# A change to a kernel

A Trainium2 kernel in raw Bass. Each change is traced through the code before it is run; then its result is given, and at the end why.

## The inputs

From the reference program:

~~~python
D_MODEL = 1024
BATCH = 1
SEQ = 512
DEPTH = 2
CHUNK = 64
Q_BLOCK = 128
N_HEADS = 8
QK_NOPE_DIM = 128
QK_ROPE_DIM = 64
V_HEAD_DIM = 128
Q_LORA_RANK = 512
KV_LORA_RANK = 256
ROPE_THETA = 10000.0
MAX_POS_OFFSET = 16384
CONV_WIDTH = 3
D_FF = ((8 * D_MODEL // 3 + 255) // 256) * 256
RMS_EPS = 1e-6
N_MLA_LAYERS = (DEPTH + 1) // 2
N_CONV_LAYERS = DEPTH // 2
MLA_IN_DIM = Q_LORA_RANK + KV_LORA_RANK + QK_ROPE_DIM
kernel_name = "hybrid_mla_shortconv_swiglu_trunk"
_drawn_inputs = setup_inputs
def setup_inputs(seed: int = 0) -> dict:
    key = jax.random.key(seed)
    ks = jax.random.split(key, 24)
    def w(k, shape, fan_in):
        return jax.random.normal(k, shape, jnp.float32) * (fan_in ** -0.5)
    def gain(k, shape):
        return 1.0 + 0.05 * jax.random.normal(k, shape, jnp.float32)
    x = jax.random.normal(ks[0], (BATCH, SEQ, D_MODEL), jnp.float32)
    offset = jax.random.randint(ks[1], (BATCH, 1), 0, MAX_POS_OFFSET, dtype=jnp.int32)
    positions = (offset + jnp.arange(SEQ, dtype=jnp.int32)[None, :]).astype(jnp.int32)
    L_a, L_b = N_MLA_LAYERS, N_CONV_LAYERS
    return {
        "x": x,
        "positions": positions,
        "mla_norm": gain(ks[2], (L_a, D_MODEL)),
        "mla_w_in": w(ks[3], (L_a, D_MODEL, MLA_IN_DIM), D_MODEL),
        "mla_g_cq": gain(ks[4], (L_a, Q_LORA_RANK)),
        "mla_g_ckv": gain(ks[5], (L_a, KV_LORA_RANK)),
        "mla_w_uq": w(ks[6], (L_a, Q_LORA_RANK, N_HEADS * (QK_NOPE_DIM + QK_ROPE_DIM)), Q_LORA_RANK),
        "mla_w_ukv": w(ks[7], (L_a, KV_LORA_RANK, N_HEADS * (QK_NOPE_DIM + V_HEAD_DIM)), KV_LORA_RANK),
        "mla_w_o": w(ks[8], (L_a, N_HEADS * V_HEAD_DIM, D_MODEL), N_HEADS * V_HEAD_DIM),
        "conv_norm": gain(ks[9], (L_b, D_MODEL)),
        "conv_w_in": w(ks[10], (L_b, D_MODEL, 3 * D_MODEL), D_MODEL),
        "conv_w": w(ks[11], (L_b, CONV_WIDTH, D_MODEL), CONV_WIDTH),
        "conv_w_out": w(ks[12], (L_b, D_MODEL, D_MODEL), D_MODEL),
        "ffn_norm": gain(ks[13], (DEPTH, D_MODEL)),
        "ffn_w_gate": w(ks[14], (DEPTH, D_MODEL, D_FF), D_MODEL),
        "ffn_w_up": w(ks[15], (DEPTH, D_MODEL, D_FF), D_MODEL),
        "ffn_w_down": w(ks[16], (DEPTH, D_FF, D_MODEL), D_FF),
        "final_norm": gain(ks[17], (D_MODEL,)),
    }
def setup_inputs(seed=0):
    import zlib
    import numpy as np
    out = dict(_drawn_inputs(seed))
    spreads = {}
    factors = {'mla_norm': 3.256,
     'mla_g_cq': 5.611,
     'mla_g_ckv': 3.639,
     'ffn_norm': 3.196,
     'conv_norm': 4.398}
    for name, (base, spread) in spreads.items():
        noise = np.random.default_rng([zlib.crc32(name.encode()), seed]).standard_normal(out[name].shape)
        drawn = base * np.exp(spread * noise) if base else spread * noise
        out[name] = __import__('jax').numpy.asarray(drawn.astype(out[name].dtype))
    for name, factor in factors.items():
        out[name] = (out[name] * factor).astype(out[name].dtype)
    return out
~~~

## The kernel

This version passes the check below. Parts that the changes do not touch are left out, as marked.

~~~python
from collections import Counter
from contextlib import ExitStack, contextmanager
import math
import numpy as np
import concourse.bass as bass
from concourse import mybir
F32 = mybir.dt.float32
F32R = mybir.dt.float32r
I32 = mybir.dt.int32
ALU = mybir.AluOpType
ACT = mybir.ActivationFunctionType
AX_X = mybir.AxisListType.X
ds = bass.ds
P = 128
SEQ = 512
TOK = SEQ // P
D = 1024
KD = D // P
HEADS, NOPE, ROPE, VDIM = 8, 128, 64, 128
QRANK, KVRANK = 512, 256
KQ, KKV = QRANK // P, KVRANK // P
D_FF = (8 * D // 3 + 255) // 256 * 256
KF = D_FF // P
CONV = 3
EPS = 1e-6
SCALE = 1.0 / math.sqrt(NOPE + ROPE)
HALF = ROPE // 2
SLOT = KD * 2 * P
PAIRS = HEADS // 2
DOWN_K = [range(0, 8), range(8, 16), range(16, KF)]
UQ_N = KQ * 2 * (NOPE + ROPE)
UKV_N = KKV * 2 * (NOPE + VDIM)
KR_N = KD * 2 * ROPE
DOWN_N = [len(ks) * 2 * P for ks in DOWN_K]
DOWN_AHEAD = (DOWN_N * 3)[2:8]
VEC_ROWS = [("mla_norm", KD), ("mla_g_cq", KQ), ("mla_g_ckv", KKV), ("ffn_norm0", KD), ("conv_norm", KD),
            ("ffn_norm1", KD), ("final_norm", KD), ("conv_w", CONV * KD)]
VEC = {}
for _name, _rows in VEC_ROWS:
    VEC[_name] = sum(r for _, r in VEC_ROWS[:len(VEC)])
N_VEC = sum(r for _, r in VEC_ROWS)
FREQ, SIGN, HALF_PI, HEAD_MASK = N_VEC, N_VEC + 1, N_VEC + 2, N_VEC + 3
N_COLS = N_VEC + 5
PT_STEP = 3 * P
QN, QR = 0, 2 * SEQ
KN = QR + SEQ
VV = KN + 2 * SEQ
PT = [VV + TOK * 2 * VDIM, VV + TOK * 2 * VDIM + TOK * PT_STEP + P]
OO = PT[1] + TOK * PT_STEP + P
CKV = OO + (HEADS - KKV) * SEQ
MASK_Q = OO + HEADS * SEQ
MASK_K = MASK_Q + P
assert MASK_K + P <= KF * SEQ
PI_BELOW = 3.1415925
ROUND = 1.5 * 2.0 ** 23
FIRST_K = 4
FIRST_N = FIRST_K * 2 * P
WARM_UP = 20
MASKED = -float(2.0 ** 93)
Q_BANKS, K_BANKS, V_BANKS, TURNED, HEAD_BANKS = (4, 5, 6), (1, 2), (4, 5), ((7, 0, 7, 0), (7, 0, 6, 0)), (3, 7)
W_O_BANKS, DOWN_BANKS, CONV_OUT_BANKS = ((4, 5), (2, 6)), ((4, 5), (6, 7)), ((0, 1), (2, 3))
ROUND_USES = dict(b0=6, b1=3, b2=3, b3=3, b4=2, b5=2, b6=2, b7=4)
PROB = [[h * 1280 + x for x in (0, 128, 384, 768)] for h in range(2)]
def two_pi_parts():
    rest, parts = 2 * math.pi, []
    for _ in range(2):
        exponent = math.floor(math.log2(rest))
        unit = 2.0 ** (exponent - 11)
        parts.append(math.floor(rest / unit) * unit)
        rest -= parts[-1]
    return parts + [rest]
class Tally:
    def __init__(self):
        self.base, self.here, self.per, self.i = Counter(), Counter(), {}, None
    def add(self, name, k=1):
        self.here[name] += k
        return self.now(name)
    def now(self, name):
        n = self.base[name] + self.here[name]
        per = self.per.get(name, 0)
        return n if self.i is None or not per else self.i * per + n
    @contextmanager
    def loop(self, engine, rounds, **per):
# ... lines 84 to 89 left out
        self.here, self.per, self.i = Counter(), {}, None
def wait(engine, semaphore, count):
    if not (isinstance(count, int) and count == 0):
        engine.wait_ge(semaphore, count)
def turned_view(t, h, qi):
    c0 = PT[h] + qi * P
    return t[:, c0:c0 + TOK * PT_STEP].rearrange("p (j c) -> p j c", j=TOK)[:, 0:qi + 1, 0:P]
def build(nc, xt, positions, vectors, weights_in, out):
    with ExitStack() as ctx:
        def sb(name, cols, dt=F32):
            return ctx.enter_context(nc.sbuf_tensor(name, [P, cols], dt))
        def sem(name):
            return ctx.enter_context(nc.semaphore(name))
        xT = sb("xT", KD * SEQ)
        a_hi, a_lo = sb("a_hi", KD * SEQ, F32R), sb("a_lo", KD * SEQ, F32R)
        mid_hi, mid_lo = sb("mid_hi", KF * SEQ, F32R), sb("mid_lo", KF * SEQ, F32R)
        raw = [sb(f"raw{s}", SLOT) for s in range(2)]
        w_hi = [sb(f"w_hi{s}", SLOT, F32R) for s in range(2)]
        w_lo = [sb(f"w_lo{s}", SLOT, F32R) for s in range(2)]
        work = sb("work", 6 * SEQ)
        cos, sin = sb("cos", SEQ), sb("sin", SEQ)
        rstd = sb("rstd", SEQ)
        acc = sb("acc", SEQ)
        sq = sb("sq", SEQ)
        ident, ones = sb("ident", P), sb("ones", P)
        vec = sb("vec", N_COLS)
        row_max, exp_bias, row_sum, row_inv = (sb(n, 8) for n in ("row_max", "exp_bias", "row_sum", "row_inv"))
        token_rms = sb("token_rms", TOK)
        query_scale = sb("query_scale", TOK)
        eps = sb("eps", 1)
        bank = [ctx.enter_context(nc.psum_tensor(f"bank{b}", [P, SEQ], F32)) for b in range(8)]
        A, MID = (a_hi, a_lo), (mid_hi, mid_lo)
        LATENT = tuple(t[:, CKV:CKV + KKV * SEQ] for t in MID)
        HEAD_OUT = tuple(t[:, OO:OO + HEADS * SEQ] for t in MID)
        def tile(t, m, n=SEQ):
            return t[:, m * SEQ:m * SEQ + n]
        x_squares = [acc[:, :]] + [tile(work, m) for m in range(6)] + [sq[:, :]]
        def gain(name, m):
            return vec[:, ds(m + VEC[name], 1)] if not isinstance(m, int) else vec[:, VEC[name] + m:VEC[name] + m + 1]
        SWAPPED = ((slice(0, ROPE), slice(ROPE, P)), (slice(ROPE, P), slice(0, ROPE)))
        def tap(t, m):
            return vec[:, VEC["conv_w"] + t * KD + m:VEC["conv_w"] + t * KD + m + 1]
        def turned_bank(h, qi):
            return bank[TURNED[h][qi]][:, 0:(qi + 1) * P].rearrange("p (j c) -> p j c", c=P)
        x_loaded = [sem(f"x_loaded{m}") for m in range(KD)]
        positions_loaded, vectors_loaded = sem("positions_loaded"), sem("vectors_loaded")
        raw_loaded = [sem(f"raw_loaded{s}") for s in range(2)]
        first_loaded, first_hi, first_split = (sem(n) for n in ("first_loaded", "first_hi", "first_split"))
        hi_split = [sem(f"hi_split{s}") for s in range(2)]
        w_split = [sem(f"w_split{s}") for s in range(2)]
        chunk_done = [sem(f"chunk_done{s}") for s in range(2)]
        drained = [sem(f"drained{b}") for b in range(8)]
        operand_ready = sem("operand_ready")
        hi_taken = sem("hi_taken")
        x_squared = sem("x_squared")
        squared = sem("squared")
        taps_started = sem("taps_started")
        x_squares_added = sem("x_squares_added")
        query_squares_added = sem("query_squares_added")
        squares_added = sem("squares_added")
        stat_summed = sem("stat_summed")
        latent_scaled = sem("latent_scaled")
        key_rotated = sem("key_rotated")
        key_rest, key_ready = sem("key_rest"), sem("key_ready")
# ... lines 154 to 156 left out
        rms_spread = sem("rms_spread")
        rms_done = sem("rms_done")
        silu_done = sem("silu_done")
        angles_ready, trig_done = sem("angles_ready"), sem("trig_done")
        masks_made, ones_made, ident_made = sem("masks_made"), sem("ones_made"), sem("ident_made")
# ... lines 162 to 176 left out
        def _(sp):
            T = Tally()
            def load_x(m):
                sp.dma_start(tile(xT, m), xt[m * P:(m + 1) * P, :]).then_inc(x_loaded[m], 16)
            def load(s, c, n=SLOT):
                wait(sp, w_split[s], T.add(f"slot{s}") - 1)
                sp.dma_start(raw[s][:, 0:n].rearrange("p (o n) -> p o n", o=1),
                             weights_in[ds(c, 1), :, 0:n].rearrange("o p n -> p o n")).then_inc(raw_loaded[s], 16)
            def loads(c0, rounds, sizes):
                per = len(sizes)
                with T.loop(sp, rounds, slot0=per // 2, slot1=per // 2) as i:
                    for k, n in enumerate(sizes):
                        load(k % 2, i * per + (c0 + k), n)
                return c0 + rounds * per
            sp.dma_start(vec[:, :], vectors).then_inc(vectors_loaded, 16)
            sp.dma_start(raw[0][:, 0:FIRST_N], weights_in[0, :, 0:FIRST_N]).then_inc(first_loaded, 16)
            load_x(0)
            load_x(1)
            T.add("slot0")
            sp.dma_start(raw[0][:, FIRST_N:], weights_in[0, :, FIRST_N:]).then_inc(raw_loaded[0], 16)
            for m in range(2, KD):
                load_x(m)
            for c, n in enumerate([SLOT, SLOT, SLOT, KR_N, UKV_N, UQ_N]):
                if c > 0:
                    load(c % 2, c, n)
            c = loads(6, PAIRS - 1, [UQ_N, UKV_N])
            c = loads(c, 2, [SLOT] * 2)
            for layer in range(2):
                c = loads(c, KF // 2, [SLOT] * 2)
                c = loads(c, 2, DOWN_N * 2)
                if layer == 0:
                    c = loads(c, 8, [SLOT] * 2)
            for m in range(KD):
                sp.wait_ge(y_ready, m + 1)
                sp.dma_start(out[m * P:(m + 1) * P, :], tile(xT, m)).then_inc(out_stored, 16)
            sp.wait_ge(out_stored, 16 * KD)
        @block.gpsimd
        def _(pool):
            pool.dma_start(sin[:, :].bitcast(I32), positions.partition_broadcast(P)).then_inc(positions_loaded, 16)
            n = [0]
            def do(instruction):
                instruction.then_inc(own, 1)
                n[0] += 1
                pool.wait_ge(own, n[0])
            for m in range(1, KD):
                pool.wait_ge(x_squared, m + 1)
                add = pool.tensor_tensor(acc[:, :], acc[:, :], x_squares[m], ALU.add)
                if m < KD - 1:
                    do(add)
                else:
                    add.then_inc(x_squares_added, 1)
            do(pool.memset(ident[:, :], 0.0))
            pool.affine_select(out=ident[:, :], in_=ident[:, :], compare_op=ALU.not_equal, fill=1.0, base=0,
                               pattern=[[-1, P]], channel_multiplier=1).then_inc(ident_made, 1)
            for m in range(1, KQ):
                pool.wait_ge(squared, KKV + m + 1)
                if m > 1:
                    pool.wait_ge(query_squares_added, m - 1)
                pool.tensor_tensor(acc[:, :], acc[:, :], sq[:, :], ALU.add).then_inc(query_squares_added, 1)
            key, turned_key, part = tile(work, 0), tile(work, 1), tile(work, 2)
            pool.wait_ge(trig_done, 3)
            pool.wait_ge(drained[0], 2)
            do(pool.tensor_tensor(turned_key, key, cos[:, :], ALU.mult))
            for to, of in SWAPPED:
                do(pool.tensor_tensor(part[to, :], key[of, :], sin[of, :], ALU.mult))
            pool.tensor_tensor(turned_key, turned_key, part, ALU.add).then_inc(key_rotated, 1)
            def split(s, n=SLOT):
                pool.wait_ge(hi_split[s], T.add(f"slot{s}"))
                pool.tensor_tensor(w_lo[s][:, 0:n], raw[s][:, 0:n], w_hi[s][:, 0:n], ALU.subtract).then_inc(w_split[s], 1)
            T = Tally()
            T.add("slot0", 3)
            T.add("slot1", 3)
            split(0, UQ_N)
            with T.loop(pool, PAIRS - 1, slot0=1, slot1=1):
# ... lines 251 to 254 left out
        def _(pe):
            T = Tally()
            def open_bank(b):
                wait(pe, drained[b], T.add(f"b{b}") - 1)
            def taken(b):
                pe.wait_ge(drained[b], T.now(f"b{b}"))
            def product(o, lhs, rhs, start, stop):
                pe.matmul(o, lhs[0], rhs[0], start=start, stop=False, skip_group_check=True)
                pe.matmul(o, lhs[0], rhs[1], start=False, stop=False, skip_group_check=True)
                return pe.matmul(o, lhs[1], rhs[0], start=False, stop=stop, skip_group_check=True)
            def slot(s, c0):
                return w_hi[s][:, c0:c0 + P], w_lo[s][:, c0:c0 + P]
            def operand(buf, k):
                return tile(buf[0], k), tile(buf[1], k)
            def chunk(s, banks, buf, ks=range(KD), first=True, last=True, ready=None, n0=0):
                pe.wait_ge(w_split[s], T.add(f"slot{s}"))
                if first:
                    for b in banks:
                        open_bank(b)
                k_tiles(s, banks, buf, ks, first, last, ready, n0).then_inc(chunk_done[s], 1)
            def k_tiles(s, banks, buf, ks, first, last, ready=None, n0=0):
                for n, k in enumerate(ks):
                    if ready is not None:
                        pe.wait_ge(operand_ready, ready + k + 1)
                    for m, b in enumerate(banks):
                        mm = product(bank[b][:, :], slot(s, ((n0 + n) * len(banks) + m) * P), operand(buf, k),
                                     first and n == 0, last and n == len(ks) - 1)
                return mm
            def stat(b, tiles):
                if tiles:
                    pe.wait_ge(squares_added, T.add("added", tiles))
                open_bank(b)
                pe.matmul(bank[b][:, :], ones[:, :], acc[:, :], start=True, stop=True).then_inc(stat_summed, 1)
            def token_stat(b):
                open_bank(b)
                for j in range(TOK):
                    mm = pe.matmul(bank[b][:, j:j + 1], acc[:, j * P:(j + 1) * P], ones[:, 0:1], start=True, stop=True)
                mm.then_inc(stat_summed, 1)
            def spread(b, diagonals):
                open_bank(b)
                for j in range(TOK):
                    pe.wait_ge(token_scales, T.add("scales"))
                    mm = pe.matmul(bank[b][:, j * P:(j + 1) * P], ones[:, :], diagonals[:, j * P:(j + 1) * P], start=True, stop=True)
                mm.then_inc(rms_spread, 1)
            pe.wait_ge(ones_made, 1)
            for _ in range(WARM_UP):
                pe.matmul(bank[7][:, 0:P], ones[:, :], ones[:, :], start=True, stop=True)
            pe.wait_ge(first_split, 1)
            k_tiles(0, [0, 1], A, range(FIRST_K), True, False, 0)
            chunk(0, [0, 1], A, range(FIRST_K, KD), False, True, 0, n0=FIRST_K)
            T.add("b0")
            T.add("b1")
            pe.wait_ge(x_squares_added, 1)
            stat(7, 0)
            chunk(1, [2, 3], A)
            pe.wait_ge(w_split[0], T.add("slot0"))
            open_bank(4)
            open_bank(5)
            k_tiles(0, [4, 5], A, range(KD // 2), True, False)
            pe.wait_ge(squares_added, T.add("added", KKV - 1))
            token_stat(6)
            k_tiles(0, [4, 5], A, range(KD // 2, KD), False, True, n0=KD // 2).then_inc(chunk_done[0], 1)
            spread(7, sq)
            chunk(1, [0], A)
            made = KD
            def key(s, h):
# ... lines 321 to 324 left out
                if h == 1:
                    mm.then_inc(keys_done, 1)
            def query(s, m, ready=None):
                b = Q_BANKS[m]
                open_bank(b)
                for k in range(KQ):
                    if ready is not None:
                        pe.wait_ge(operand_ready, ready + k + 1)
                    mm = product(bank[b][:, :], slot(s, (k * 3 + m) * P), operand(A, k), k == 0, k == KQ - 1)
                if m == 2:
                    mm.then_inc(rotary_done, 1)
                if m == 1:
                    mm.then_inc(chunk_done[s], 1)
# ... lines 338 to 347 left out
            def scores():
                queries = [T.now("b4") - 1, T.now("b5") - 1]
                pe.wait_ge(rope_ready, T.add("rope"))
                for h in range(2):
# ... lines 352 to 355 left out
                    for qi in range(TOK):
                        L = (qi + 1) * P
# ... lines 358 to 454 left out
            def ffn(made):
                chunk(0, [0, 1], A, ready=made)
                stat(4, KD)
                chunk(1, [2, 3], A)
                with T.loop(pe, KF // 2 - 1, slot0=1, slot1=1, b0=1, b1=1, b2=1, b3=1):
                    chunk(0, [0, 1], A)
                    chunk(1, [2, 3], A)
                made += KD
                with T.loop(pe, 2, slot0=3, slot1=3, b4=1, b5=1, b6=1, b7=1):
                    for c in range(6):
                        banks, ks = DOWN_BANKS[c // 3], DOWN_K[c % 3]
                        if c % 3 < 2:
                            chunk(c % 2, banks, MID, ks, c % 3 == 0, False, ready=made if c < 3 else None)
                        else:
                            pe.wait_ge(w_split[c % 2], T.add(f"slot{c % 2}"))
                            for m, b in enumerate(banks):
                                for n, k in enumerate(ks):
                                    if c < 3 and m == 0:
                                        pe.wait_ge(operand_ready, made + k + 1)
                                    mm = product(bank[b][:, :], slot(c % 2, (n * 2 + m) * P), operand(MID, k), False, k == KF - 1)
                                mm.then_inc((tile_summed, chunk_done[c % 2])[m], 1)
                return made + KF
            made = ffn(made)
# ... lines 478 to 489 left out
            spread(1, work)
        @block.scalar
        def _(act):
            T = Tally()
            def split(s, n=SLOT):
                k = T.add(f"slot{s}")
                act.wait_ge(raw_loaded[s], k * 16)
                wait(act, chunk_done[s], k - 1)
                act.activation(w_hi[s][:, 0:n], raw[s][:, 0:n], ACT.Copy).then_inc(hi_split[s], 1)
            def rms(b, width):
                act.wait_ge(stat_summed, T.add("stat"))
                act.activation(bank[b][:, :], bank[b][:, :], ACT.Sqrt, bias=eps[:, 0:1], scale=1.0 / width).then_inc(rms_done, 1)
            def token_rms_of(b, width):
                act.wait_ge(stat_summed, T.add("stat"))
                act.activation(token_rms[:, :], bank[b][:, 0:TOK], ACT.Sqrt, bias=eps[:, 0:1], scale=1.0 / width).then_inc(drained[b], 1)
            def take(dst, src, scale=1.0):
                act.activation(dst, src, ACT.Copy, scale=scale).then_inc(hi_taken, 1)
            def square(src, dst, ring):
                if ring:
                    wait(act, squares_added, max(0, T.add("added") - ring))
                act.activation(dst, src, ACT.Square).then_inc(squared, 1)
            def banks_used(uses):
                for b, n in uses.items():
                    T.add(b, n)
            def square_drained(b, src, dst, ring):
                act.wait_ge(drained[b], T.add(f"b{b}"))
                square(src, dst, ring)
            def take_x(ms):
                for m in ms:
                    act.wait_ge(x_loaded[m], 16)
                    take(tile(a_hi, m), tile(xT, m), gain("mla_norm", m))
                    act.activation(x_squares[m], tile(xT, m), ACT.Square).then_inc(x_squared, 1)
            act.wait_ge(first_loaded, 16)
            act.activation(w_hi[0][:, 0:FIRST_N], raw[0][:, 0:FIRST_N], ACT.Copy).then_inc(first_hi, 1)
            act.wait_ge(vectors_loaded, 16)
            take_x(range(2))
            T.add("slot0")
            act.wait_ge(raw_loaded[0], 16)
            act.activation(w_hi[0][:, FIRST_N:], raw[0][:, FIRST_N:], ACT.Copy).then_inc(hi_split[0], 1)
            take_x(range(2, KD))
            split(1)
            act.wait_ge(ones_made, 1)
            rms(7, D)
            split(0)
            square_drained(0, tile(work, KQ), acc[:, :], 0)
            square_drained(1, tile(work, KQ + 1), sq[:, :], 1)
            split(1, KR_N)
            act.wait_ge(angles_ready, 1)
            act.activation(sin[:, :], cos[:, :], ACT.Sin, scale=vec[:, SIGN:SIGN + 1]).then_inc(trig_done, 1)
            act.activation(cos[:, :], cos[:, :], ACT.Abs).then_inc(trig_done, 1)
            act.wait_ge(trig_done, 2)
            act.activation(cos[:, :], cos[:, :], ACT.Sin, bias=vec[:, HALF_PI:HALF_PI + 1], scale=-1.0).then_inc(trig_done, 1)
            token_rms_of(6, KVRANK)
            square_drained(2, work[:, 0:SEQ], acc[:, :], 0)
            act.wait_ge(rms_spread, 1)
            square_drained(3, tile(work, 1), sq[:, :], 0)
            act.wait_ge(latent_scaled, 1)
            take(tile(LATENT[0], 0), tile(work, KQ))
            T.add("b7")
            act.wait_ge(drained[7], T.add("b7"))
            take(tile(LATENT[0], 1), tile(work, KQ + 1))
            split(0, UKV_N)
            for m in (2, 3):
                act.wait_ge(query_squares_added, m - 1)
                square_drained(2 + m, tile(work, m), sq[:, :], 0)
            split(1, UQ_N)
            act.wait_ge(chunk_done[1], T.now("slot1") - 1)
            for m in range(KQ):
                take(tile(a_hi, m), tile(work, m), gain("mla_g_cq", m))
            banks_used(dict(b0=1, b6=1))
            def keys():
                act.wait_ge(keys_done, T.add("keys"))
                for h, b in enumerate(K_BANKS):
                    take(tile(mid_hi[:, KN:], h), bank[b][:, :])
            def queries(s):
                act.wait_ge(chunk_done[s], T.now(f"slot{s}"))
                for h in range(2):
                    take(tile(mid_hi[:, QN:], h), bank[Q_BANKS[h]][:, :])
            def values(s):
                act.wait_ge(chunk_done[s], T.now(f"slot{s}"))
                for h, b in enumerate(V_BANKS):
                    take(tile(mid_hi[:, VV:], h), bank[b][:, :])
            def exps(h):
                for qi in range(TOK):
                    act.wait_ge(max_ready, T.add("max"))
                    k, L = h * TOK + qi, (qi + 1) * P
                    act.activation(work[:, PROB[h][qi]:PROB[h][qi] + L], bank[qi][:, 0:L], ACT.Exp, bias=exp_bias[:, k:k + 1],
                                   scale=query_scale[:, qi:qi + 1], accum_out=row_sum[:, k:k + 1]).then_inc(drained[qi], 1)
            def normalised(h):
                for qi in range(TOK):
                    act.wait_ge(inverse_ready, T.add("inverse"))
                    k, pr = h * TOK + qi, work[:, PROB[h][qi]:PROB[h][qi] + (qi + 1) * P]
                    act.activation(pr, pr, ACT.Copy, scale=row_inv[:, k:k + 1]).then_inc(probs_ready, 1)
            def turned(h, tiles):
                for qi in tiles:
                    act.wait_ge(probs_turned, T.add("turned"))
                    take(turned_view(mid_hi, h, qi), turned_bank(h, qi))
            def rotary_queries():
                act.wait_ge(rotated, T.add("rotated"))
                for h in range(2):
                    take(tile(MID[h][:, QR:], 0), tile(work, 5))
# ... lines 591 to 635 left out
            def silus():
                act.wait_ge(drained[1], T.add("b1"))
                for b in range(2):
                    act.activation(tile(work, 2 + b), tile(work, b), ACT.Silu).then_inc(silu_done, 1)
            def ffn(last):
                split(0)
                rms(4, D)
                silus()
                split(1)
                with T.loop(act, KF // 2 - 1, slot0=1, slot1=1, b1=1):
                    split(0)
                    silus()
                    split(1)
                banks_used(dict(b0=KF // 2, b2=KF // 2, b3=KF // 2, b4=1))
                residuals(DOWN_BANKS, 3, DOWN_AHEAD, last)
# ... lines 651 to 666 left out
        def _(v):
            T = Tally()
            def do(instruction):
                instruction.then_inc(step, 1)
                T.add("step")
            def settle():
                v.wait_ge(step, T.now("step"))
            def drain(b, instruction):
                instruction.then_inc(drained[b], 1)
                T.add(f"b{b}")
            def ready(instruction):
                instruction.then_inc(operand_ready, 1)
                T.add("operand")
            def all_ready():
                v.wait_ge(operand_ready, T.now("operand"))
            def landed(*banks):
                for b in banks:
                    v.wait_ge(drained[b], T.now(f"b{b}"))
            def done(s):
                v.wait_ge(chunk_done[s], T.now(f"slot{s}"))
            def split(s, n=SLOT):
                v.wait_ge(hi_split[s], T.add(f"slot{s}"))
                v.tensor_tensor(w_lo[s][:, 0:n], raw[s][:, 0:n], w_hi[s][:, 0:n], ALU.subtract).then_inc(w_split[s], 1)
            def at(t, m):
                return t[:, ds(m * SEQ, SEQ)]
            def normed(name, ms):
                for m in ms:
                    do(v.tensor_scalar(at(a_hi, m), at(xT, m), gain(name, m), None, ALU.mult))
# ... lines 695 to 698 left out
            def clear_acc():
                wait(v, squares_added, T.now("added"))
                do(v.memset(acc[:, :], 0.0))
                settle()
            def add_squares(buffers):
                for buf in buffers:
                    wait(v, squares_added, T.now("added"))
                    v.wait_ge(squared, T.add("squared"))
                    T.add("added")
                    v.tensor_tensor(acc[:, :], acc[:, :], buf, ALU.add).then_inc(squares_added, 1)
            def inverse_rms(b):
                v.wait_ge(rms_done, T.add("rms"))
                drain(b, v.reciprocal(rstd[:, :], bank[b][:, :]))
                landed(b)
            def scaled(m, b):
                drain(b, v.tensor_tensor(tile(work, m), bank[b][:, :], rstd[:, :], ALU.mult))
            def taken():
                v.wait_ge(hi_taken, T.add("taken"))
            def lo(dst, src, hi):
                return v.tensor_tensor(dst, src, hi, ALU.subtract)
            def rotate(dst, tmp, src, b=None):
                do(v.tensor_tensor(dst, src, cos[:, :], ALU.mult))
                for to, of in SWAPPED:
# ... lines 722 to 729 left out
                T.add("rotated")
            def diagonals(dst):
                do(v.reciprocal(query_scale[:, :], token_rms[:, :]))
                settle()
                for j in range(TOK):
                    v.tensor_scalar(dst[:, j * P:(j + 1) * P], ident[:, :], query_scale[:, j:j + 1], None, ALU.mult).then_inc(token_scales, 1)
            v.memset(eps[:, :], EPS)
            v.memset(ones[:, :], 1.0).then_inc(ones_made, 1)
            mask_q, mask_k = (mid_hi[:, c:c + P].bitcast(F32) for c in (MASK_Q, MASK_K))
            v.memset(mask_q[:, 0:P // 2], 1.0)
            v.memset(mask_q[:, P // 2:P], 0.0)
            v.memset(mask_k[:, 0:P // 2], 0.0)
            v.memset(mask_k[:, P // 2:P], MASKED).then_inc(masks_made, 1)
            v.wait_ge(vectors_loaded, 16)
            for m in range(KD):
                if m == 0:
                    v.wait_ge(first_hi, 1)
                    v.tensor_tensor(w_lo[0][:, 0:FIRST_N], raw[0][:, 0:FIRST_N], w_hi[0][:, 0:FIRST_N], ALU.subtract).then_inc(first_split, 1)
                taken()
                ready(v.scalar_tensor_tensor(tile(a_lo, m), tile(xT, m), gain("mla_norm", m), tile(a_hi, m).bitcast(F32),
                                             ALU.mult, ALU.subtract))
                if m == 2:
                    v.wait_ge(hi_split[0], T.add("slot0"))
                    v.tensor_tensor(w_lo[0][:, FIRST_N:], raw[0][:, FIRST_N:], w_hi[0][:, FIRST_N:], ALU.subtract).then_inc(w_split[0], 1)
            split(1)
            angle, turns = cos[:, :], sin[:, :]
            v.wait_ge(positions_loaded, 16)
            do(v.tensor_copy(angle, turns.bitcast(I32)))
            settle()
            do(v.tensor_scalar(angle, angle, vec[:, FREQ:FREQ + 1], None, ALU.mult))
            settle()
            for unit in (2048.0, 1.0):
                do(v.tensor_scalar(turns, angle, 1.0 / (2 * math.pi * unit), ROUND, ALU.mult, ALU.add))
                settle()
                do(v.tensor_scalar(turns, turns, ROUND, None, ALU.subtract))
                settle()
                for part in two_pi_parts():
                    do(v.scalar_tensor_tensor(angle, turns, -part * unit, angle, ALU.mult, ALU.add))
                    settle()
            v.tensor_scalar(angle, angle, PI_BELOW, -PI_BELOW, ALU.min, ALU.max).then_inc(angles_ready, 1)
            split(0)
            inverse_rms(7)
            scaled(4, 0)
            scaled(5, 1)
            T.add("squared")
            add_squares([sq[:, :]])
            done(1)
            scaled(0, 2)
            scaled(1, 3)
            v.wait_ge(ident_made, 1)
            v.wait_ge(drained[6], T.add("b6"))
            diagonals(sq)
            split(1, KR_N)
            v.wait_ge(rms_spread, 1)
            for t in range(KKV):
                c = tile(work, KQ + t)
                ins = v.scalar_tensor_tensor(c, c, gain("mla_g_ckv", t), bank[7][:, :], ALU.mult, ALU.mult)
                if t == 0:
                    ins.then_inc(latent_scaled, 1)
                else:
# ... lines 790 to 803 left out
            def keys():
                for h, b in enumerate(K_BANKS):
                    taken()
                    drain(b, lo(tile(mid_lo[:, KN:], h), bank[b][:, :], tile(mid_hi[:, KN:], h)))
            def queries():
                for h in range(2):
                    b = Q_BANKS[h]
                    taken()
                    drain(b, lo(tile(mid_lo[:, QN:], h), bank[b][:, :], tile(mid_hi[:, QN:], h)))
            def rotate_queries():
                v.wait_ge(rotary_done, T.add("rope"))
                rotate(tile(work, 5), sq[:, :], bank[Q_BANKS[2]][:, :], b=Q_BANKS[2])
# ... lines 816 to 828 left out
            def values():
                for h, b in enumerate(V_BANKS):
                    taken()
                    drain(b, lo(tile(mid_lo[:, VV:], h), bank[b][:, :], tile(mid_hi[:, VV:], h)))
# ... lines 833 to 840 left out
            def inverse_sums(h):
                for qi in range(TOK):
                    k = h * TOK + qi
                    v.wait_ge(drained[qi], T.add(f"b{qi}"))
                    v.reciprocal(row_inv[:, k:k + 1], row_sum[:, k:k + 1]).then_inc(inverse_ready, 1)
            def turned(h, tiles):
                for qi in tiles:
                    taken()
                    drain(TURNED[h][qi], lo(turned_view(mid_lo, h, qi), turned_bank(h, qi), turned_view(mid_hi, h, qi)))
# ... lines 850 to 864 left out
            def rotary_key():
                taken()
                lo(tile(work, 2), tile(work, 1), tile(a_hi, KQ + KKV)).then_inc(key_rest, 1)
# ... lines 868 to 900 left out
            def add_result(b, m):
                drain(b, v.tensor_tensor(at(xT, m), bank[b][:, :], at(xT, m), ALU.add))
            def next_operands(banks, ms, name):
                landed(*banks)
                if name:
                    normed(name, ms)
                add_squares([tile(work, 4), tile(work, 5)])
# ... lines 908 to 942 left out
            def ffn(name):
                ffn_round(0, first=True)
                with T.loop(v, KF // 2 - 1, slot0=1, slot1=1, b0=1, b1=1, b2=1, b3=1, step=4, silu=2, operand=2) as i:
                    ffn_round(i * 2 + 2)
                def down_round(m, last):
                    for c in range(6):
                        if c % 3 == 2:
                            pair = c // 3
                            banks, ms = DOWN_BANKS[pair], [m + (2 * pair + k) for k in range(2)]
                            v.wait_ge(tile_summed, T.add("summed"))
                            add_result(banks[0], ms[0])
                            done(c % 2)
                            add_result(banks[1], ms[1])
                            next_operands(banks, ms, name)
                        if not (last and c >= 4):
                            split(c % 2, DOWN_AHEAD[c])
                if name:
                    with T.loop(v, 2, slot0=3, slot1=3, summed=2, b4=1, b5=1, b6=1, b7=1, step=4, squared=4, added=4, operand=4) as i:
                        down_round(i * 4, False)
                else:
                    down_round(0, False)
                    down_round(4, True)
# ... lines 965 to 1008 left out
                inner_operands(m, 0)
                split(c % 2)
            conv_out()
            ffn(None)
            v.wait_ge(drained[0], T.add("b0"))
            diagonals(work)
            v.wait_ge(rms_spread, 2)
            for m in range(KD):
                v.scalar_tensor_tensor(tile(xT, m), tile(xT, m), gain("final_norm", m), bank[1][:, :], ALU.mult, ALU.mult).then_inc(y_ready, 1)
def columns(w, cols):
    return w.reshape(-1, P, w.shape[1])[:, :, cols].transpose(1, 0, 2).reshape(P, -1)
def weight_stream(w):
    def span(c0, n=2 * P):
        return list(range(c0, c0 + n))
# ... lines 1023 to 1028 left out
    def pair(weight, h, parts):
        return columns(weight, [c for at, n in parts for g in (h, h + 1) for c in span(g * sum(n for _, n in parts) + at, n)])
# ... lines 1031 to 1050 left out
def kernel(**inputs):
# ... lines 1052 to 1056 left out
    for c, chunk in enumerate(chunks):
# ... lines 1058 to 1060 left out
    freq = np.float32(1) / np.power(10000.0, np.arange(0, ROPE, 2) / ROPE).astype(np.float32)
    constants = np.stack([np.tile(freq, P // HALF), np.repeat([1, -1], P // 2), np.full(P, math.pi / 2),
                          np.tile(np.repeat([1, 0], HALF), 2), np.tile(np.repeat([0, 1], HALF), 2)])
    constants = constants.astype(np.float32)
    vectors = np.concatenate([r.reshape(-1, P) for r in rows] + [constants]).T
    arrays = {
        "xt": np.ascontiguousarray(w["x"][0].T),
        "positions": w["positions"],
        "vectors": np.ascontiguousarray(vectors),
        "weights_in": weights,
    }
    nc = bacc.Bacc("TRN2", target_bir_lowering=False, num_devices=1)
    args = {n: nc.dram_tensor(n, a.shape, mybir.dt.from_np(a.dtype), kind="ExternalInput").ap() for n, a in arrays.items()}
    out = nc.dram_tensor("out", (D, SEQ), F32, kind="ExternalOutput").ap()
# ... lines 1075 to 1078 left out
~~~

## The check

Each version is built for the chip and then run in the instruction-level simulator with its race detector on. The run must end, and the outputs must be finite and agree with the reference within bounds. A version can fail by a data race, a semaphore race, a deadlock, NaN or inf, wrong values, a read of memory that it has not written, or a refusal by the build. The simulator fills memory that was never written with NaN and refuses most reads of bytes that still belong to an earlier tile. The race detector takes semaphore waits and drains, with what follows from them, as order. Queue order serves between TensorE's matmuls and transposes, except in the row-tile case below; on another engine it does not order a compute instruction's write after an earlier compute instruction's read, whatever the distance. It also counts as data races, when nothing orders them, two engines on one PSUM bank and 32-partition quadrant, reads included; two matmuls from different row tiles of one tiling mode into one bank and quadrant; and two Pool instructions in which different Q7 cores both read or both write the same 16 partitions, the cores being counted from each operand's start partition. A wait on an engine's compute instruction covers its earlier compute instructions. Most reads of SBUF or PSUM bytes last written under another tensor's name are refused, padding included.

## Change 1, to the kernel above

~~~diff
--- before.py
+++ after.py
@@ -53,9 +53,8 @@
 assert MASK_K + P <= KF * SEQ
 PI_BELOW = 3.1415925
 ROUND = 1.5 * 2.0 ** 23
-FIRST_K = 4
-FIRST_N = FIRST_K * 2 * P
-WARM_UP = 20
+FIRST_PIECES = ((0, 0, 1), (0, 1, 4), (0, 4, KD), (1, 0, 4), (1, 4, KD))
+WARM_UP = 17
 MASKED = -float(2.0 ** 93)
 Q_BANKS, K_BANKS, V_BANKS, TURNED, HEAD_BANKS = (4, 5, 6), (1, 2), (4, 5), ((7, 0, 7, 0), (7, 0, 6, 0)), (3, 7)
 W_O_BANKS, DOWN_BANKS, CONV_OUT_BANKS = ((4, 5), (2, 6)), ((4, 5), (6, 7)), ((0, 1), (2, 3))
@@ -94,7 +93,7 @@
 def turned_view(t, h, qi):
     c0 = PT[h] + qi * P
     return t[:, c0:c0 + TOK * PT_STEP].rearrange("p (j c) -> p j c", j=TOK)[:, 0:qi + 1, 0:P]
-def build(nc, xt, positions, vectors, weights_in, out):
+def build(nc, x, xt, positions, vectors, weights_in, out):
     with ExitStack() as ctx:
         def sb(name, cols, dt=F32):
             return ctx.enter_context(nc.sbuf_tensor(name, [P, cols], dt))
@@ -115,6 +114,7 @@
         vec = sb("vec", N_COLS)
         row_max, exp_bias, row_sum, row_inv = (sb(n, 8) for n in ("row_max", "exp_bias", "row_sum", "row_inv"))
         token_rms = sb("token_rms", TOK)
+        token_sum = sb("token_sum", TOK + 1)
         query_scale = sb("query_scale", TOK)
         eps = sb("eps", 1)
         bank = [ctx.enter_context(nc.psum_tensor(f"bank{b}", [P, SEQ], F32)) for b in range(8)]
@@ -123,7 +123,11 @@
         HEAD_OUT = tuple(t[:, OO:OO + HEADS * SEQ] for t in MID)
         def tile(t, m, n=SEQ):
             return t[:, m * SEQ:m * SEQ + n]
-        x_squares = [acc[:, :]] + [tile(work, m) for m in range(6)] + [sq[:, :]]
+        x_tokens = [(work[:, j * D:(j + 1) * D], j, slice(0, D)) for j in range(TOK - 1)]
+        x_tokens += [(acc[:, :], TOK - 1, slice(0, SEQ)), (sq[:, :], TOK - 1, slice(SEQ, D))]
+        def piece(t, i):
+            s, k0, k1 = FIRST_PIECES[i]
+            return t[s][:, k0 * 2 * P:k1 * 2 * P]
         def gain(name, m):
             return vec[:, ds(m + VEC[name], 1)] if not isinstance(m, int) else vec[:, VEC[name] + m:VEC[name] + m + 1]
         SWAPPED = ((slice(0, ROPE), slice(ROPE, P)), (slice(ROPE, P), slice(0, ROPE)))
@@ -134,17 +138,20 @@
         x_loaded = [sem(f"x_loaded{m}") for m in range(KD)]
         positions_loaded, vectors_loaded = sem("positions_loaded"), sem("vectors_loaded")
         raw_loaded = [sem(f"raw_loaded{s}") for s in range(2)]
-        first_loaded, first_hi, first_split = (sem(n) for n in ("first_loaded", "first_hi", "first_split"))
+        piece_loaded = [sem(f"piece_loaded{i}") for i in range(len(FIRST_PIECES))]
+        piece_hi = sem("piece_hi")
+        piece_split = [sem(f"piece_split{i}") for i in range(len(FIRST_PIECES))]
+        tokens_loaded = [sem(f"tokens_loaded{i}") for i in range(TOK + 1)]
+        tokens_squared, tokens_summed = sem("tokens_squared"), sem("tokens_summed")
         hi_split = [sem(f"hi_split{s}") for s in range(2)]
         w_split = [sem(f"w_split{s}") for s in range(2)]
+        piece_split[2], piece_split[4] = w_split
         chunk_done = [sem(f"chunk_done{s}") for s in range(2)]
         drained = [sem(f"drained{b}") for b in range(8)]
         operand_ready = sem("operand_ready")
         hi_taken = sem("hi_taken")
-        x_squared = sem("x_squared")
         squared = sem("squared")
         taps_started = sem("taps_started")
-        x_squares_added = sem("x_squares_added")
         query_squares_added = sem("query_squares_added")
         squares_added = sem("squares_added")
         stat_summed = sem("stat_summed")
@@ -188,17 +195,27 @@
                     for k, n in enumerate(sizes):
                         load(k % 2, i * per + (c0 + k), n)
                 return c0 + rounds * per
+            def load_piece(i):
+                sl, k0, k1 = FIRST_PIECES[i]
+                sp.dma_start(piece(raw, i), weights_in[sl, :, k0 * 2 * P:k1 * 2 * P]).then_inc(piece_loaded[i], 16)
+            load_x(0)
             sp.dma_start(vec[:, :], vectors).then_inc(vectors_loaded, 16)
-            sp.dma_start(raw[0][:, 0:FIRST_N], weights_in[0, :, 0:FIRST_N]).then_inc(first_loaded, 16)
-            load_x(0)
+            load_piece(0)
             load_x(1)
+            load_piece(1)
+            load_x(2)
+            load_x(3)
+            load_piece(2)
+            for m in range(4, KD):
+                load_x(m)
+            load_piece(3)
+            load_piece(4)
+            for i, (to, j, cols) in enumerate(x_tokens):
+                sp.dma_start(to, x[j * P:(j + 1) * P, cols]).then_inc(tokens_loaded[i], 16)
             T.add("slot0")
-            sp.dma_start(raw[0][:, FIRST_N:], weights_in[0, :, FIRST_N:]).then_inc(raw_loaded[0], 16)
-            for m in range(2, KD):
-                load_x(m)
-            for c, n in enumerate([SLOT, SLOT, SLOT, KR_N, UKV_N, UQ_N]):
-                if c > 0:
-                    load(c % 2, c, n)
+            T.add("slot1")
+            for c, n in [(2, SLOT), (3, KR_N), (4, UKV_N), (5, UQ_N)]:
+                load(c % 2, c, n)
             c = loads(6, PAIRS - 1, [UQ_N, UKV_N])
             c = loads(c, 2, [SLOT] * 2)
             for layer in range(2):
@@ -218,13 +235,6 @@
                 instruction.then_inc(own, 1)
                 n[0] += 1
                 pool.wait_ge(own, n[0])
-            for m in range(1, KD):
-                pool.wait_ge(x_squared, m + 1)
-                add = pool.tensor_tensor(acc[:, :], acc[:, :], x_squares[m], ALU.add)
-                if m < KD - 1:
-                    do(add)
-                else:
-                    add.then_inc(x_squares_added, 1)
             do(pool.memset(ident[:, :], 0.0))
             pool.affine_select(out=ident[:, :], in_=ident[:, :], compare_op=ALU.not_equal, fill=1.0, base=0,
                                pattern=[[-1, P]], channel_multiplier=1).then_inc(ident_made, 1)
@@ -299,14 +309,18 @@
             pe.wait_ge(ones_made, 1)
             for _ in range(WARM_UP):
                 pe.matmul(bank[7][:, 0:P], ones[:, :], ones[:, :], start=True, stop=True)
-            pe.wait_ge(first_split, 1)
-            k_tiles(0, [0, 1], A, range(FIRST_K), True, False, 0)
-            chunk(0, [0, 1], A, range(FIRST_K, KD), False, True, 0, n0=FIRST_K)
-            T.add("b0")
-            T.add("b1")
-            pe.wait_ge(x_squares_added, 1)
-            stat(7, 0)
-            chunk(1, [2, 3], A)
+            def first_chunk(s, banks, ready):
+                T.add(f"slot{s}")
+                for b in banks:
+                    open_bank(b)
+                for i, (at, k0, k1) in enumerate(FIRST_PIECES):
+                    if at == s:
+                        pe.wait_ge(piece_split[i], 1)
+                        mm = k_tiles(s, banks, A, range(k0, k1), k0 == 0, k1 == KD, ready, n0=k0)
+                mm.then_inc(chunk_done[s], 1)
+            first_chunk(0, [0, 1], 0)
+            first_chunk(1, [2, 3], None)
+            spread(7, sq)
             pe.wait_ge(w_split[0], T.add("slot0"))
             open_bank(4)
             open_bank(5)
@@ -493,8 +507,8 @@
             T = Tally()
             def split(s, n=SLOT):
                 k = T.add(f"slot{s}")
-                act.wait_ge(raw_loaded[s], k * 16)
-                wait(act, chunk_done[s], k - 1)
+                act.wait_ge(raw_loaded[s], (k - 1) * 16)
+                act.wait_ge(chunk_done[s], k - 1)
                 act.activation(w_hi[s][:, 0:n], raw[s][:, 0:n], ACT.Copy).then_inc(hi_split[s], 1)
             def rms(b, width):
                 act.wait_ge(stat_summed, T.add("stat"))
@@ -518,19 +532,31 @@
                 for m in ms:
                     act.wait_ge(x_loaded[m], 16)
                     take(tile(a_hi, m), tile(xT, m), gain("mla_norm", m))
-                    act.activation(x_squares[m], tile(xT, m), ACT.Square).then_inc(x_squared, 1)
-            act.wait_ge(first_loaded, 16)
-            act.activation(w_hi[0][:, 0:FIRST_N], raw[0][:, 0:FIRST_N], ACT.Copy).then_inc(first_hi, 1)
+            def first_split(i):
+                act.wait_ge(piece_loaded[i], 16)
+                act.activation(piece(w_hi, i), piece(raw, i), ACT.Copy).then_inc(piece_hi, 1)
             act.wait_ge(vectors_loaded, 16)
-            take_x(range(2))
+            take_x([0])
+            first_split(0)
+            take_x([1])
+            first_split(1)
+            take_x([2, 3])
+            first_split(2)
+            take_x(range(4, KD))
+            first_split(3)
+            first_split(4)
             T.add("slot0")
-            act.wait_ge(raw_loaded[0], 16)
-            act.activation(w_hi[0][:, FIRST_N:], raw[0][:, FIRST_N:], ACT.Copy).then_inc(hi_split[0], 1)
-            take_x(range(2, KD))
-            split(1)
-            act.wait_ge(ones_made, 1)
-            rms(7, D)
+            T.add("slot1")
+            for i, (tokens, j, _) in enumerate(x_tokens):
+                act.wait_ge(tokens_loaded[i], 16)
+                act.activation(tokens, tokens, ACT.Square, accum_out=token_sum[:, i:i + 1]).then_inc(tokens_squared, 1)
             split(0)
+            act.wait_ge(tokens_summed, 1)
+            act.activation(token_rms[:, :], token_sum[:, 0:TOK], ACT.Sqrt, bias=eps[:, 0:1], scale=1.0 / D).then_inc(rms_done, 1)
+            T.add("rms")
+            act.wait_ge(rms_spread, 1)
+            act.activation(rstd[:, :], bank[7][:, :], ACT.Copy).then_inc(drained[7], 1)
+            T.add("b7")
             square_drained(0, tile(work, KQ), acc[:, :], 0)
             square_drained(1, tile(work, KQ + 1), sq[:, :], 1)
             split(1, KR_N)
@@ -541,11 +567,10 @@
             act.activation(cos[:, :], cos[:, :], ACT.Sin, bias=vec[:, HALF_PI:HALF_PI + 1], scale=-1.0).then_inc(trig_done, 1)
             token_rms_of(6, KVRANK)
             square_drained(2, work[:, 0:SEQ], acc[:, :], 0)
-            act.wait_ge(rms_spread, 1)
+            act.wait_ge(rms_spread, 2)
             square_drained(3, tile(work, 1), sq[:, :], 0)
             act.wait_ge(latent_scaled, 1)
             take(tile(LATENT[0], 0), tile(work, KQ))
-            T.add("b7")
             act.wait_ge(drained[7], T.add("b7"))
             take(tile(LATENT[0], 1), tile(work, KQ + 1))
             split(0, UKV_N)
@@ -740,35 +765,50 @@
             v.memset(mask_q[:, P // 2:P], 0.0)
             v.memset(mask_k[:, 0:P // 2], 0.0)
             v.memset(mask_k[:, P // 2:P], MASKED).then_inc(masks_made, 1)
+            def first_split(i):
+                v.wait_ge(piece_hi, i + 1)
+                v.tensor_tensor(piece(w_lo, i), piece(raw, i), piece(w_hi, i), ALU.subtract).then_inc(piece_split[i], 1)
+            def x_rest(ms):
+                for m in ms:
+                    taken()
+                    ready(v.scalar_tensor_tensor(tile(a_lo, m), tile(xT, m), gain("mla_norm", m), tile(a_hi, m).bitcast(F32),
+                                                 ALU.mult, ALU.subtract))
             v.wait_ge(vectors_loaded, 16)
-            for m in range(KD):
-                if m == 0:
-                    v.wait_ge(first_hi, 1)
-                    v.tensor_tensor(w_lo[0][:, 0:FIRST_N], raw[0][:, 0:FIRST_N], w_hi[0][:, 0:FIRST_N], ALU.subtract).then_inc(first_split, 1)
-                taken()
-                ready(v.scalar_tensor_tensor(tile(a_lo, m), tile(xT, m), gain("mla_norm", m), tile(a_hi, m).bitcast(F32),
-                                             ALU.mult, ALU.subtract))
-                if m == 2:
-                    v.wait_ge(hi_split[0], T.add("slot0"))
-                    v.tensor_tensor(w_lo[0][:, FIRST_N:], raw[0][:, FIRST_N:], w_hi[0][:, FIRST_N:], ALU.subtract).then_inc(w_split[0], 1)
-            split(1)
+            x_rest([0])
+            first_split(0)
+            x_rest([1])
+            first_split(1)
+            x_rest([2, 3])
+            first_split(2)
+            x_rest(range(4, KD))
+            first_split(3)
+            first_split(4)
+            T.add("slot0")
+            T.add("slot1")
             angle, turns = cos[:, :], sin[:, :]
+            def less_turns(unit):
+                do(v.tensor_scalar(turns, angle, 1.0 / (2 * math.pi * unit), ROUND, ALU.mult, ALU.add))
+                settle()
+                do(v.tensor_scalar(turns, turns, ROUND, None, ALU.subtract))
+                settle()
+                for part in two_pi_parts():
+                    do(v.scalar_tensor_tensor(angle, turns, -part * unit, angle, ALU.mult, ALU.add))
+                    settle()
             v.wait_ge(positions_loaded, 16)
             do(v.tensor_copy(angle, turns.bitcast(I32)))
             settle()
             do(v.tensor_scalar(angle, angle, vec[:, FREQ:FREQ + 1], None, ALU.mult))
             settle()
-            for unit in (2048.0, 1.0):
-                do(v.tensor_scalar(turns, angle, 1.0 / (2 * math.pi * unit), ROUND, ALU.mult, ALU.add))
-                settle()
-                do(v.tensor_scalar(turns, turns, ROUND, None, ALU.subtract))
-                settle()
-                for part in two_pi_parts():
-                    do(v.scalar_tensor_tensor(angle, turns, -part * unit, angle, ALU.mult, ALU.add))
-                    settle()
+            less_turns(2048.0)
+            v.wait_ge(tokens_squared, TOK + 1)
+            v.tensor_tensor(token_sum[:, TOK - 1:TOK], token_sum[:, TOK - 1:TOK], token_sum[:, TOK:TOK + 1], ALU.add).then_inc(tokens_summed, 1)
+            split(0)
+            v.wait_ge(ident_made, 1)
+            v.wait_ge(rms_done, T.add("rms"))
+            diagonals(sq)
+            less_turns(1.0)
             v.tensor_scalar(angle, angle, PI_BELOW, -PI_BELOW, ALU.min, ALU.max).then_inc(angles_ready, 1)
-            split(0)
-            inverse_rms(7)
+            v.wait_ge(drained[7], T.add("b7"))
             scaled(4, 0)
             scaled(5, 1)
             T.add("squared")
@@ -776,11 +816,10 @@
             done(1)
             scaled(0, 2)
             scaled(1, 3)
-            v.wait_ge(ident_made, 1)
             v.wait_ge(drained[6], T.add("b6"))
             diagonals(sq)
             split(1, KR_N)
-            v.wait_ge(rms_spread, 1)
+            v.wait_ge(rms_spread, 2)
             for t in range(KKV):
                 c = tile(work, KQ + t)
                 ins = v.scalar_tensor_tensor(c, c, gain("mla_g_ckv", t), bank[7][:, :], ALU.mult, ALU.mult)
@@ -1012,7 +1051,7 @@
             ffn(None)
             v.wait_ge(drained[0], T.add("b0"))
             diagonals(work)
-            v.wait_ge(rms_spread, 2)
+            v.wait_ge(rms_spread, 3)
             for m in range(KD):
                 v.scalar_tensor_tensor(tile(xT, m), tile(xT, m), gain("final_norm", m), bank[1][:, :], ALU.mult, ALU.mult).then_inc(y_ready, 1)
 def columns(w, cols):
@@ -1064,6 +1103,7 @@
     constants = constants.astype(np.float32)
     vectors = np.concatenate([r.reshape(-1, P) for r in rows] + [constants]).T
     arrays = {
+        "x": w["x"][0],
         "xt": np.ascontiguousarray(w["x"][0].T),
         "positions": w["positions"],
         "vectors": np.ascontiguousarray(vectors),
~~~

### Trace

1. Hunks in order.
- Constants: `FIRST_PIECES` cuts slot 0 at k 0-1, 1-4, 4-8 and slot 1 at 0-4, 4-8; `WARM_UP` is 17.
- `build` gains the DRAM input `x` [512, 1024].
- New SBUF tensor `token_sum` [128, 5].
- `x_tokens`: `work[:, 0:3072]` as three blocks of 1024, then `acc` and `sq` for the halves of token block 3; helper `piece`.
- Semaphores: new `piece_loaded`, `piece_hi`, `piece_split`, `tokens_loaded`, `tokens_squared`, `tokens_summed`; `piece_split[2], piece_split[4]` alias `w_split`; `x_squared`, `x_squares_added` go.
- Sync: five piece loads, five token loads.
- Pool: the seven adds into `acc` go.
- TensorE: `first_chunk` twice, then `spread(7, sq)` replaces `stat(7, 0)`.
- ScalarE: `split` waits `(k - 1) * 16`; piece copies, Square with `accum_out`, Sqrt into `token_rms`, copy of bank 7 into `rstd`; `rms_spread` 2.
- VectorE: piece subtracts, add in `token_sum`, an extra `diagonals(sq)`, no `inverse_rms(7)`, `rms_spread` 2 and 3.
- Host: `x` added to `arrays`.

2. Slot counts. Piece 2 raises `w_split[0]` to 1 and piece 4 raises `w_split[1]` to 1. Sync's `load(0, 2)` has k=2 and waits `w_split[0] >= 1`. That subtract follows those of pieces 0 and 1 on VectorE, and each waited `piece_hi`, so every read of `raw[0]` is covered. `raw_loaded[s]` no longer gets a first increment, so chunk 2 brings it to 16. ScalarE `split(0)` has k=2 and waits `(2-1)*16 = 16` and `chunk_done[0] >= 1`, which `first_chunk(0)` supplies. In loops `k` is an expression and `(k - 1) * 16` replaces `k * 16` uniformly. `piece_hi >= i + 1` counts one engine only. TensorE columns: `((n0 + n) * 2 + m) * P` with `n0=k0` gives 256 to 1023 for piece 1, equal to `k0*2*P:k1*2*P`. These agree.

3. Does `hi_split` keep its count? Before, the first use of each slot incremented `hi_split[s]`: the line `activation(w_hi[0][:, FIRST_N:] ...).then_inc(hi_split[0], 1)` and `split(1)`. Now both first uses increment `piece_hi` only, and no alias joins `piece_hi` to `hi_split`. ScalarE's first `split(0)` therefore brings `hi_split[0]` to 1.
VectorE does `T.add("slot0")` after `first_split(4)`, then its `split(0)` runs the unchanged `v.wait_ge(hi_split[s], T.add(f"slot{s}"))`, which waits `hi_split[0] >= 2`. The diff alters the ScalarE `split` but not the VectorE or Pool one. The value available is 1.

4. Can the second increment arrive? It comes from ScalarE's `split(0, UKV_N)`, k=3, which waits `raw_loaded[0] >= 32` and `chunk_done[0] >= 2`.
- `raw_loaded[0] = 32` needs `load(0, 4, UKV_N)`, which waits `w_split[0] >= 2`. That increment is the subtract in VectorE's blocked `split(0)`.
- ScalarE stops even earlier. After `split(0)` it waits `tokens_summed >= 1`, which VectorE's add gives before the blocked wait, so the Sqrt runs. Next is `act.wait_ge(rms_spread, 1)`. `spread(7, sq)` waits `token_scales >= 1`, and those increments come from `diagonals(sq)`, which stands after `split(0)` on VectorE.
The cycle is VectorE on `hi_split[0] >= 2`, ScalarE on `rms_spread >= 1`, TensorE on `token_scales >= 1`, back to VectorE. Left-out lines before this point in those programs are only declarations (154-156, 162-176) and helper definitions; the other left-out lines run later in program order and cannot add an increment. The stall occurs on every schedule.

5. What executes before the stall, and could it fail first? Each new access:
- Token loads write `work`, `acc`, `sq` under their own names. Nothing touches these earlier, since the Pool adds and `x_squares` are gone. The Squares wait `tokens_loaded[i] >= 16`, one semaphore per DMA, as the Trainium skill's page "DMA: Bandwidth & Descriptors" advises for transfers in flight. Shapes are [128, 1024] three times and [128, 512] twice.
- `token_sum[:, i]` is written by `accum_out` for i = 0..4. VectorE's add waits `tokens_squared >= 5`, and the Sqrt waits `tokens_summed >= 1`, so columns 0..3 are ordered.
- `eps`: the wait `act.wait_ge(ones_made, 1)` is removed. The memset of `eps` precedes VectorE's add, and a wait on that add covers earlier VectorE instructions. Closed by `tokens_summed`.
- `take_x` reads `vec` after `vectors_loaded` and `xT` after `x_loaded[m]`. `x_rest` waits `hi_taken` through `taken()`, with counts 1 to 8 in the same order.
- `first_chunk(0)` waits `operand_ready >= k + 1` (ready 0 is not None). `first_chunk(1)` follows those waits on the same queue. `open_bank` counts b0..b3 to 1 with no wait, replacing the two `T.add` lines.
- ScalarE `split(0)` overwrites `w_hi[0]` after `chunk_done[0]`. VectorE's reads of `w_hi[0]` are covered through `w_split[0]`, the load and `raw_loaded[0]`.
- `load(1, 3, KR_N)` overwrites `raw[1]` after `w_split[1] >= 1`.
- `less_turns(2048.0)` keeps a `settle()` after each step.
- Pool makes `ident`, then parks on `squared >= 4`.
None of these is unordered.

6. Semaphores before the stall. `w_split[0]` receives one increment, from VectorE, and is waited at 1 by Sync and TensorE. `hi_split[0]` receives one. `step` and `piece_hi` are single-engine. No wait has two candidate increments.

7. Build. `token_sum` adds 20 bytes per partition plus any padding; growth is small. Semaphores: 18 created, 5 removed, a net 13 against the 256 on the core, of which some are reserved; the left-out declarations prevent an exact total. Activation with `accum_out` and in-place operands already appear in `exps` and `normalised`, and the page "ScalarE: Activation LUTs" lists an accumulator output for ACTIVATE. ScalarE reading bank 7 into SBUF is legal. How `build` receives `args` is in left-out lines of `kernel`.

8. Remaining places, beyond the stall. `rms_spread` counts 1, 2, 3 match three `spread` calls. b7 on TensorE is 1 at the first spread and 2 at the second, which waits `drained[7] >= 1` from ScalarE's copy; ScalarE's removed `T.add("b7")` is replaced by the earlier one. `stat_summed` loses one increment and ScalarE's `rms(7, D)` loses the matching count. `rms_done` keeps one increment. The second `diagonals(sq)` follows `landed` order through `drained[6]`. VectorE's `split(1, KR_N)` and Pool's `split(0, UQ_N)` carry the same off-by-one, waiting for 2 and 4 where 1 and 3 are supplied, but they are never reached.

9. Weighing. The cycle of steps 3 and 4 is certain on every schedule, and steps 5 and 6 found nothing unordered ahead of it. A refusal by the build is possible only through unseen totals and ranks well below. The forecast is a deadlock at VectorE's first `split(0)`, waiting for `hi_split[0] >= 2` while the semaphore stays at 1.

Verdict before the run: it deadlocks (chance of passing: 2 in 100).

### Result

The version deadlocked.

~~~text
DeadlockException: Deadlock detected!
simulate(): machine quiescent with 45 timeline(s) still parked — deadlock:
  core 0 I-3262: parked on SemWait { wait: SyncWait { sync_type: semaphore, id: 158, ant_name: Some("rms_spread"), wait_mode: sem_ge_imm, wait_value: Some(1), wait_reg: None }, receive_overhead_ns: 8 }
  core 0 I-370: parked on SemWait { wait: SyncWait { sync_type: semaphore, id: 146, ant_name: Some("squared"), wait_mode: sem_ge_imm, wait_value: Some(4), wait_reg: None }, receive_overhead_ns: 35 }
  core 0 I-3837: parked on SemWait { wait: SyncWait { sync_type: semaphore, id: 130, ant_name: Some("hi_split0"), wait_mode: sem_ge_imm, wait_value: Some(2), wait_reg: None }, receive_overhead_ns: 7 }
  core 0 I-535: parked on SemWait { wait: SyncWait { sync_type: semaphore, id: 156, ant_name: Some("token_scales"), wait_mode: sem_ge_imm, wait_value: Some(1), wait_reg: None }, receive_overhead_ns: 29 }
[cut]
~~~

## Trying a fix

Step 3 found this fault: `hi_split0` is parked at 2 because piece 2 raises only `piece_hi`. Step 4 ties in `rms_spread` and `token_scales`. The repair gives both slots their first `hi_split` increment, which also cures step 8's VectorE and Pool waits. The message is cut.

~~~diff
--- before.py
+++ after.py
@@ -140,5 +140,5 @@
         raw_loaded = [sem(f"raw_loaded{s}") for s in range(2)]
         piece_loaded = [sem(f"piece_loaded{i}") for i in range(len(FIRST_PIECES))]
-        piece_hi = sem("piece_hi")
+        piece_hi = [sem(f"piece_hi{i}") for i in range(len(FIRST_PIECES))]
         piece_split = [sem(f"piece_split{i}") for i in range(len(FIRST_PIECES))]
         tokens_loaded = [sem(f"tokens_loaded{i}") for i in range(TOK + 1)]
@@ -147,4 +147,5 @@
         w_split = [sem(f"w_split{s}") for s in range(2)]
         piece_split[2], piece_split[4] = w_split
+        piece_hi[2], piece_hi[4] = hi_split
         chunk_done = [sem(f"chunk_done{s}") for s in range(2)]
         drained = [sem(f"drained{b}") for b in range(8)]
@@ -535,5 +536,5 @@
             def first_split(i):
                 act.wait_ge(piece_loaded[i], 16)
-                act.activation(piece(w_hi, i), piece(raw, i), ACT.Copy).then_inc(piece_hi, 1)
+                act.activation(piece(w_hi, i), piece(raw, i), ACT.Copy).then_inc(piece_hi[i], 1)
             act.wait_ge(vectors_loaded, 16)
             take_x([0])
@@ -767,5 +768,5 @@
             v.memset(mask_k[:, P // 2:P], MASKED).then_inc(masks_made, 1)
             def first_split(i):
-                v.wait_ge(piece_hi, i + 1)
+                v.wait_ge(piece_hi[i], 1)
                 v.tensor_tensor(piece(w_lo, i), piece(raw, i), piece(w_hi, i), ALU.subtract).then_inc(piece_split[i], 1)
             def x_rest(ms):
~~~

Pieces 2 and 4 now raise `hi_split` to 1, so ScalarE's next `split` of each slot makes it 2, as VectorE waits. Those later increments follow VectorE's waits for 1 through `w_split`, so they do not race. Four more semaphores are created, a small risk. A second fault hidden behind the stall weighs more, although the printed counts of `rms_spread`, `drained[7]` and `rms_done` agree. Chance of passing: 85 in 100.

The patched version passed the check.

The run confirms the recounted `hi_split` counts on every engine that waits on them and shows no second fault; the patched version was not run on a chip. The patch cures the fault: each slot's last first piece again gives the increment that the tallies count. It gives up no overlap and no part of the change. The two semaphores first created as `piece_hi[2]` and `piece_hi[4]` now serve nothing. The alias has no other printed place to mend.

## Why change 1 failed

Where a tally counts a slot's use, that use must raise each per-slot semaphore that is waited on at the tally's count, or the waits must be lowered to match, as `(k - 1) * 16` does for `raw_loaded`. Otherwise the k-th use gives only increment k − 1 while the waits ask for k. The rule comes from the code. Before the change, the copy into `w_hi[0][:, FIRST_N:]` and ScalarE's `split(1)` supplied the first ones. A chip would hang too: the Trainium skill's page "Debugging Trainium Hangs" lists unsatisfiable semaphore waits as a cause.

The trace in hindsight. Step 3 decided it, and step 4 named three of the four printed waits; step 5 named the fourth, `squared` 4. One phrase is false: step 8's "follows `landed` order". The `landed(b)` call went with `inverse_rms(7)`; the ordering line is `v.wait_ge(drained[6], T.add("b6"))`. Step 8's later off-by-ones, 2 against 1 and 4 against 3, recount correctly, and the patched version supplies the missing increments. Step 4's "only declarations" was a guess about left-out lines, and step 7 rested on unseen totals and on how `build` receives `args`. The first run reached the simulator, which settles the build doubt.

To carry over. When the first use of a slot moves to new semaphores while the tally still counts it, list every per-slot semaphore that lost an increment (`raw_loaded` and `hi_split` here) and recount every wait on it, on every engine.
